# A change to a kernel

A Trainium2 kernel in Tile for eight cores. Each change is traced through the code before it is run; then its result is given, and at the end why.

## The inputs

From the reference program:

~~~python
D_MODEL = 2048
BATCH = 1
SEQ = 512
DEPTH = 1
HEAD_DIM = 64
A_HEADS = 8
A_WIDTH = A_HEADS * HEAD_DIM
DILATED_PAIRS = ((128, 1), (512, 4), (2048, 16))
B_WIDTH = 512
CONV_WIDTH = 31
C_Q_HEADS = 16
C_KV_HEADS = 2
C_WIDTH = C_Q_HEADS * HEAD_DIM
C_WINDOW = 128
MIX_WIDTH = A_WIDTH + B_WIDTH + C_WIDTH
IN_WIDTHS = (A_WIDTH, A_WIDTH, A_WIDTH,
             B_WIDTH, B_WIDTH,
             C_WIDTH, C_KV_HEADS * HEAD_DIM, C_KV_HEADS * HEAD_DIM)
IN_WIDTH = sum(IN_WIDTHS)
D_FF = -(-(8 * D_MODEL) // (3 * 256)) * 256
BLOCK = 128
EPS = 1e-6
kernel_name = "hybrid_dilated_conformer_swa_sink_block"
_drawn_inputs = setup_float32
def setup_float32(seed: int = 0) -> dict:
    key = jax.random.key(0)
    ks = jax.random.split(key, 17)
    f32 = jnp.float32
    nrm = lambda k, shp: jax.random.normal(k, shp, dtype=f32)
    return {
        "x": nrm(ks[0], (BATCH, SEQ, D_MODEL)),
        "norm1_g": 1.0 + 0.02 * nrm(ks[1], (DEPTH, D_MODEL)),
        "w_in": nrm(ks[2], (DEPTH, D_MODEL, IN_WIDTH)) * D_MODEL ** -0.5,
        "a_q_g": 1.0 + 0.02 * nrm(ks[3], (DEPTH, HEAD_DIM)),
        "a_k_g": 1.0 + 0.02 * nrm(ks[4], (DEPTH, HEAD_DIM)),
        "conv_w": nrm(ks[5], (DEPTH, CONV_WIDTH, B_WIDTH)) * CONV_WIDTH ** -0.5,
        "conv_b": 0.02 * nrm(ks[6], (DEPTH, B_WIDTH)),
        "conv_ln_g": 1.0 + 0.02 * nrm(ks[7], (DEPTH, B_WIDTH)),
        "conv_ln_b": 0.02 * nrm(ks[8], (DEPTH, B_WIDTH)),
        "c_q_g": 1.0 + 0.02 * nrm(ks[9], (DEPTH, HEAD_DIM)),
        "c_k_g": 1.0 + 0.02 * nrm(ks[10], (DEPTH, HEAD_DIM)),
        "c_sinks": 0.5 * nrm(ks[11], (DEPTH, C_Q_HEADS)),
        "w_out": nrm(ks[12], (DEPTH, MIX_WIDTH, D_MODEL)) * MIX_WIDTH ** -0.5,
        "norm2_g": 1.0 + 0.02 * nrm(ks[13], (DEPTH, D_MODEL)),
        "w_gate": nrm(ks[14], (DEPTH, D_MODEL, D_FF)) * D_MODEL ** -0.5,
        "w_up": nrm(ks[15], (DEPTH, D_MODEL, D_FF)) * D_MODEL ** -0.5,
        "w_down": nrm(ks[16], (DEPTH, D_FF, D_MODEL)) * D_FF ** -0.5,
    }
def setup_float32(seed=0):
    import zlib
    import numpy as np
    out = dict(_drawn_inputs(seed))
    spreads = {}
    factors = {'norm1_g': 6.191,
     'a_q_g': 8.0,
     'a_k_g': 8.0,
     'conv_b': 17.287,
     'conv_ln_g': 35.366,
     'conv_ln_b': 36.42,
     'c_q_g': 8.0,
     'c_k_g': 8.0,
     'c_sinks': 200.0,
     'norm2_g': 12.438}
    for name, (base, spread) in spreads.items():
        noise = np.random.default_rng([zlib.crc32(name.encode()), seed]).standard_normal(out[name].shape)
        drawn = base * np.exp(spread * noise) if base else spread * noise
        out[name] = __import__('jax').numpy.asarray(drawn.astype(out[name].dtype))
    for name, factor in factors.items():
        out[name] = (out[name] * factor).astype(out[name].dtype)
    return out
def setup_inputs():
    return {k: jnp.asarray(v).astype(jnp.bfloat16) for k, v in setup_float32(0).items()}
~~~

## The kernel

This version passes the check below.

~~~python
import contextlib
import numpy as np
import ml_dtypes
import concourse.bass as bass
from concourse import mybir
BF = mybir.dt.bfloat16
F32 = mybir.dt.float32
FR = mybir.dt.float32r
A = mybir.AluOpType
AF = mybir.ActivationFunctionType
AX = mybir.AxisListType
EPS = 1e-6
NEG = -1e30
GROUP = [list(range(8))]
ALL = ("core_a", "core_b", "hbm")
def input_shard_spec():
    return {
        "conv_w": (None, None, ALL),
        "conv_b": (None, ALL),
        "conv_ln_g": (None, ALL),
        "conv_ln_b": (None, ALL),
        "c_sinks": (None, ALL),
        "w_out": (None, None, ALL),
        "norm2_g": (None, ALL),
        "w_gate": (None, None, ALL),
        "w_up": (None, None, ALL),
        "w_down": (None, None, ALL),
    }
def _tables():
    i = np.arange(128)[:, None]
    j = np.arange(128)[None, :]
    ident = (i == j).astype(np.float32)
    ident2 = (i % 64 == np.arange(64)[None, :]).astype(np.float32)
    blk = (i // 64 == j // 64).astype(np.float32) / 64.0
    def mult(dist):
        m = ((dist >= 0) & (dist <= 128)).astype(np.float32)
        m += ((dist >= 0) & (dist % 4 == 0))
        m += ((dist >= 0) & (dist % 16 == 0))
        return m
    mC = [np.where((128 * d + i - j >= 0) & (128 * d + i - j <= 127), 0.0, NEG) for d in (1, 0)]
    ms = [mult(128 * d + i - j) for d in (3, 2, 1, 0)]
    ln = [np.where(m > 0, np.log(np.maximum(m, 1)), NEG).astype(np.float32) for m in ms]
    hi = [m.astype(ml_dtypes.bfloat16).astype(np.float32) for m in ln]
    lo = [np.where(m > 0, a - b, 0.0) for m, a, b in zip(ms, ln, hi)]
    t1 = np.concatenate([ident, ident2, blk], 1)
    t2 = np.concatenate(mC + hi + lo, 1)
    return t1.astype(ml_dtypes.bfloat16), t2.astype(ml_dtypes.bfloat16)
def kernel(tc, ins, outs):
    nc = tc.nc
    V, S, G, T = nc.vector, nc.scalar, nc.gpsimd, nc.tensor
    out = outs[0]
    t1np, t2np = _tables()
    t1d = nc.inline_tensor(t1np, name="tab1")
    t2d = nc.inline_tensor(t2np, name="tab2")
    dep_info = mybir.DependencyInfo(mybir.DependencyClass.Sync, mybir.DependencyReason.DATA)
    def after(a, b):
        tc.add_manual_dep(a.ins, b.ins.name, dep_info)
    cst = tc.sbuf_pool(name="cst", bufs=1)
    main = tc.sbuf_pool(name="main", bufs=1)
    wk = tc.sbuf_pool(name="wk", bufs=2)
    stack = contextlib.ExitStack()
    psp = tc.psum_pool(name="psp", bufs=8)
    order = tc.manual_schedule(engines={mybir.EngineType.Activation, mybir.EngineType.PE, mybir.EngineType.DVE})
    with cst as cp, main as mp, wk as wp, psp as pp, order:
        def bank():
            return pp.tile([128, 512], F32, name="bank", tag="bank")
        def bankb():
            return pp.tile([128, 1024], BF, name="bankb", tag="bank")
        t1 = cp.tile([128, 320], BF, name="t1")
        ident, ident2, blk = t1[:, 0:128], t1[:, 128:192], t1[:, 192:320]
        identr = cp.tile([128, 128], FR, name="identr")
        ones = cp.tile([128, 128], BF, name="ones")
        onesf = cp.tile([128, 128], F32, name="onesf")
        g1 = cp.tile([128, 16], F32, name="g1")
        vec = cp.tile([128, 8], F32, name="vec")
        ckg = cp.tile([128, 64], BF, name="ckg")
        sink = cp.tile([128, 2], BF, name="sink")
        qs = cp.tile([128, 2], F32, name="qs")
        skf = cp.tile([128, 2], F32, name="skf")
        nsk = cp.tile([128, 2], F32, name="nsk")
        wo = mp.tile([128, 2, 8, 256], BF, name="wo")
        wgu = mp.tile([128, 16, 1408], BF, name="wgu")
        xs = mp.tile([128, 4, 256], BF, name="xs")
        mixAB = [mp.tile([128, 256], BF, name=f"mixAB{h}") for h in range(2)]
        mixC = [mp.tile([128, 256], BF, name=f"mixC{h}") for h in range(2)]
        gAB = [mp.tile([128, 8, 256], BF, name=f"gAB{h}") for h in range(2)]
        gC = [mp.tile([128, 8, 256], BF, name=f"gC{h}") for h in range(2)]
        x1 = mp.tile([128, 2, 512], BF, name="x1")
        x1g = [mp.tile([128, 2, 256], BF, name=f"x1g{h}") for h in range(2)]
        gX = [mp.tile([128, 8, 512], BF, name=f"gX{h}") for h in range(2)]
        st1 = [mp.tile([1, 512], F32, name=f"st1{h}") for h in range(2)]
        gst1 = [mp.tile([8, 512], F32, name=f"gst1{h}") for h in range(2)]
        st2 = [mp.tile([1, 256], F32, name=f"st2{h}") for h in range(2)]
        gst2 = [mp.tile([8, 256], F32, name=f"gst2{h}") for h in range(2)]
        RB = [mp.tile([128, 256], F32, name=f"RB{h}") for h in range(2)]
        gA = [[mp.tile([128, 8, 256], BF, name=f"gA0{i}") for i in range(5)], []]
        gL = [mp.tile([128, 4, 256], BF, name="gL0"), None]
        cur = [None, 0]
        def bcast(dst, src, pattern="R p f -> S p R f", sizes=None):
            cc = cur[0]
            s = cc.sems[cur[1]]
            cur[1] += 1
            inc = cc.remote_dma_broadcast_einops(dst, src, remote_sem=s, repeat=pattern, sizes=sizes)
            cc.wait_inc(s, inc, acquire=[dst])
        def sigmoid(dst, src, tmp):
            V.tensor_scalar(tmp, src, -43.0, None, A.max)
            S.activation(tmp, tmp, AF.Exp, scale=-1.0)
            S.activation(tmp, tmp, AF.Ln, bias=1.0)
            S.activation(dst, tmp, AF.Exp, scale=-1.0)
        def fill(g, n):
            r = None
            for _ in range(n):
                r = next(g, None)
            return r
        def drain(g):
            r = None
            for v in g:
                r = v
            return r
        hooks = {}
        def gate_up(hf):
            gx = gX[hf][:].rearrange("p r (m c) -> p (r m) c", m=2)
            def finish(i, pg):
                pgv = pg[:].rearrange("p (t c) -> p t c", t=2)
                np_ = 128 if i < 5 else 64
                gu = wp.tile([128, 2, 256], BF, name="gu")
                if i < 5:
                    V.tensor_tensor(gu[:], pgv, RB[hf][:].unsqueeze(1).to_broadcast([128, 2, 256]), A.mult)
                else:
                    V.tensor_tensor(gu[0:64, 0, :], pg[0:64, 0:256], RB[hf][0:64, :], A.mult)
                    V.tensor_tensor(gu[0:64, 1, :], pg[64:128, 0:256], RB[hf][64:128, :], A.mult)
                sg = wp.tile([128, 256], F32, name="sg", tag="sg")
                sgv = sg[0:np_, :]
                sigmoid(sgv, gu[0:np_, 0, :], sgv)
                yield
                yield
                yield
                yield
                yield
                at = wp.tile([128, 256], BF, name="at")
                V.tensor_tensor(gu[0:np_, 0, :], gu[0:np_, 0, :], gu[0:np_, 1, :], A.mult)
                done = V.tensor_tensor(at[0:np_, :], gu[0:np_, 0, :], sgv, A.mult)
                if i < 5:
                    bcast(gA[hf][i][:], at[:])
                else:
                    bcast(gL[hf][:], at[0:64, :], "R (q a) f -> S (R q) a f", {"a": 4})
                for f in hooks.get((hf, i), ()):
                    after(f, done)
            fin = iter(())
            for i in range(6):
                pg = bank()
                n = 0
                for t in range(2 if i < 5 else 1):
                    c0 = t * 768 + i * 128 if i < 5 else 640
                    for k in range(16):
                        T.matmul(pg[:, t * 256:(t + 1) * 256], wgu[:, k, c0:c0 + 128], gx[:, k, :], start=k == 0, stop=k == 15)
                        n += 1
                        if n % 2 == 0:
                            next(fin, None)
                        yield
                drain(fin)
                fin = finish(i, pg)
            drain(fin)
            yield
        coll = tc.collective(
            replica_groups=GROUP,
            shared_outs=[t[:] for t in gAB + gC + gst1 + gX + gst2 + gA[0] + [gL[0]]],
            sems=18,
        )
        with tc.sbuf_pool(name="early", bufs=1) as ep, coll as cc:
            cur[:] = [cc, 0]
            hT = ep.tile([128, 16, 512], BF, name="hT")
            w = ep.tile([128, 16, 576], BF, name="w")
            t2 = ep.tile([128, 1280], BF, name="t2")
            mskC, mskH, mskL = t2[:, 0:256], t2[:, 256:768], t2[:, 768:1280]
            g1s = ep.tile([16, 128], BF, name="g1s")
            stg = ep.tile([32, 128], BF, name="stg")
            cw = ep.tile([32, 64], BF, name="cw")
            w2 = ep.tile([128, 16], F32, name="w2")
            Wd = ep.tile([128, 16, 64], BF, name="Wd")
            hp = ep.tile([128, 544], BF, name="hp")
            ss = ep.tile([128, 4], F32, name="ss")
            ssp = ep.tile([128, 4], F32, name="ssp")
            msx = ep.tile([128, 4], F32, name="msx")
            e2x = ep.tile([128, 4], F32, name="e2x")
            rs = ep.tile([128, 4], F32, name="rs")
            kss = ep.tile([128, 4], F32, name="kss")
            dgE = ep.tile([128, 4, 128], BF, name="dgE")
            qA = ep.tile([64, 512], FR, name="qA")
            kA = ep.tile([64, 512], FR, name="kA")
            qC = ep.tile([64, 2, 512], FR, name="qC")
            kC = ep.tile([64, 512], FR, name="kC")
            vA = ep.tile([128, 4, 64], BF, name="vA")
            vC = ep.tile([128, 4, 64], BF, name="vC")
            ckn = ep.tile([128, 4, 64], FR, name="ckn")
            xh = [t[:].rearrange("p (r k) c -> p r (k c)", r=2) for t in gX]
            def x(rb, c0, c1):
                return xh[rb // 2][:, rb % 2, c0:c1]
            S.dma_start(out=t1[:], in_=t1d[:, :])
            S.dma_start(out=g1s[:], in_=ins["norm1_g"][0].rearrange("(k p) -> k p", p=128))
            G.memset(stg[:], 0.0)
            G.memset(cw[:], 0.0)
            V.memset(ones[:], 1.0)
            V.memset(onesf[:], 1.0)
            V.memset(hp[:], 0.0)
            pid = nc.sync.partition_id()
            kv = nc.sync.snap(pid // 4)
            xv = ins["x"][0]
            xr = xv.rearrange("(r p) c -> p r c", p=128)
            wi = ins["w_in"][0].rearrange("(k p) c -> p k c", p=128)
            def load_w(c0, off, n, k0=0, k1=16):
                nc.sync.dma_start(out=w[:, k0:k1, c0:c0 + n], in_=wi[:, k0:k1, bass.ds(off, n)])
            def load_x(c0, c1):
                for h in range(2):
                    nc.sync.dma_start(out=xh[h][:, :, c0:c1], in_=xr[:, h * 2:h * 2 + 2, c0:c1])
            load_x(0, 512)
            load_x(512, 1024)
            load_w(0, 1536 + pid * 64, 64, 0, 8)
            load_w(64, 2048 + pid * 64, 64, 0, 8)
            load_x(1024, 1536)
            load_x(1536, 2048)
            load_w(0, 1536 + pid * 64, 64, 8, 16)
            load_w(64, 2048 + pid * 64, 64, 8, 16)
            G.dma_start(out=cw[0:31, :], in_=ins["conv_w"][0])
            G.dma_start(out=sink[:], in_=ins["c_sinks"][0:1, :].to_broadcast([128, 2]))
            G.dma_start(out=stg[0:2, :], in_=ins["norm2_g"][0].rearrange("(k p) -> k p", p=128))
            def small(q, row, c0, nm):
                q.dma_start(out=stg[row:row + 1, c0:c0 + 64], in_=ins[nm][0:1, :])
            small(G, 4, 0, "conv_b")
            small(G, 5, 0, "conv_ln_g")
            small(G, 6, 0, "conv_ln_b")
            load_w(128, 2560 + pid * 128, 128, 0, 8)
            load_w(128, 2560 + pid * 128, 128, 8, 16)
            small(nc.sync, 3, 0, "c_q_g")
            small(nc.sync, 3, 64, "c_q_g")
            small(nc.sync, 2, 0, "a_q_g")
            small(nc.sync, 2, 64, "a_k_g")
            nc.sync.dma_start(out=ckg[:], in_=ins["c_k_g"][0:1, :].to_broadcast([128, 64]))
            load_w(256, 1024 + pid * 64, 64)
            load_w(320, 3712 + kv * 64, 64)
            load_w(384, 3584 + kv * 64, 64)
            load_w(448, pid * 64, 64)
            load_w(512, 512 + pid * 64, 64)
            nc.sync.dma_start(out=t2[:], in_=t2d[:, :])
            wov = ins["w_out"][0]
            nc.sync.dma_start(out=wo[:, 1, :, :], in_=wov[1024:2048, :].rearrange("(r p) c -> p r c", p=128))
            nc.sync.dma_start(out=xs[:], in_=xr[:, :, bass.ds(pid * 256, 256)])
            nc.sync.dma_start(out=wo[0:64, 0, :, :], in_=wov[0:512, :].rearrange("(r p) c -> p r c", p=64))
            nc.sync.dma_start(out=wo[64:128, 0, :, :], in_=wov[512:1024, :].rearrange("(r p) c -> p r c", p=64))
            wgv = ins["w_gate"][0].rearrange("(k p) c -> p k c", p=128)
            wuv = ins["w_up"][0].rearrange("(k p) c -> p k c", p=128)
            gu2 = []
            for kc in range(2):
                k8 = slice(kc * 8, kc * 8 + 8)
                nc.sync.dma_start(out=wgu[:, k8, 0:256], in_=wgv[:, k8, 0:256])
                gu2.append(nc.sync.dma_start(out=wgu[:, k8, 768:1024], in_=wuv[:, k8, 0:256]))
            gu2 = []
            for kc in range(4):
                k4 = slice(kc * 4, kc * 4 + 4)
                gu2.append(nc.sync.dma_start(out=wgu[:, k4, 256:704], in_=wgv[:, k4, 256:704]))
                gu2.append(nc.sync.dma_start(out=wgu[:, k4, 1024:1408], in_=wuv[:, k4, 256:640]))
            gu2.append(nc.sync.dma_start(out=wgu[:, :, 704:768], in_=wuv[:, :, 640:704]))
            def paced(inst, n=1):
                for _ in range(n):
                    if gu2:
                        after(gu2.pop(0), inst)
            S.preload_act_table_set("natural_log_exp_and_others")
            pv = bankb()
            T.transpose(pv[:, 0:16], g1s[:, :], ident[0:16, 0:16])
            V.tensor_copy(g1[:], pv[:, 0:16])
            ug = bank()
            for c in range(4):
                for j in range(2):
                    pb = bankb()
                    for i in range(2):
                        k = c * 4 + j * 2 + i
                        for rb in range(4):
                            T.transpose(pb[:, i * 512 + rb * 128:i * 512 + (rb + 1) * 128], x(rb, k * 128, (k + 1) * 128), ident)
                    for i in range(2):
                        k = c * 4 + j * 2 + i
                        if i == 0:
                            V.tensor_scalar(hT[:, k, :], pb[:, 0:512], g1[:, k:k + 1], None, A.mult)
                        else:
                            S.activation(hT[:, k, :], pb[:, 512:1024], AF.Copy, scale=g1[:, k:k + 1])
                if c < 3:
                    V.scalar_tensor_tensor(x(3, c * 512, c * 512 + 512), x(3, c * 512, c * 512 + 512), 1.0, x(3, c * 512, c * 512 + 512), A.mult, A.mult,
                                           accum_out=ssp[:, c:c + 1])
                if c == 1:
                    for k in range(8):
                        T.matmul(ug[:], w[:, k, 0:128], hT[:, k, :], start=k == 0, stop=False)
            S.activation(x(0, 0, 2048), x(0, 0, 2048), AF.Square, accum_out=ss[:, 0:1])
            V.scalar_tensor_tensor(x(1, 0, 2048), x(1, 0, 2048), 1.0, x(1, 0, 2048), A.mult, A.mult, accum_out=ss[:, 1:2])
            def row_stats(h):
                c = slice(h * 2, h * 2 + 2)
                V.tensor_scalar(msx[:, c], ss[:, c], 1.0 / 2048, EPS, A.mult, A.add)
                S.activation(rs[:, c], msx[:, c], AF.Ln)
                S.activation(rs[:, c], rs[:, c], AF.Exp, scale=-0.5)
                V.tensor_scalar(e2x[:, c], msx[:, c], EPS, None, A.mult)
                V.tensor_tensor(dgE[:, c, :], ident.unsqueeze(1).to_broadcast([128, 2, 128]), e2x[:, c].unsqueeze(2).to_broadcast([128, 2, 128]), A.mult)
            row_stats(0)
            for k in range(8, 16):
                T.matmul(ug[:], w[:, k, 0:128], hT[:, k, :], start=False, stop=k == 15)
            def proj(c0, n0, n1):
                ps = bank()
                for k in range(16):
                    yield T.matmul(ps[:, 0:n1 - n0], w[:, k, c0:c0 + 128], hT[:, k, n0:n1], start=k == 0, stop=k == 15)
                yield ps
            def vck(h2):
                pr = bank()
                prv = pr[:, 0:384].rearrange("p (b c) -> p b c", b=2)
                for b in range(2):
                    rb = h2 * 2 + b
                    for k in range(16):
                        yield T.matmul(prv[:, b, :], hT[:, k, rb * 128:(rb + 1) * 128], w[:, k, 256:448], start=k == 0, stop=k == 15)
                yield prv
            def conv(h):
                yp = bank()
                for i in range(16):
                    yield T.matmul(yp[0:64, 0:256], Wd[:, i, :], hp[:, h * 256 + 2 * i:h * 256 + 2 * i + 256], start=i == 0, stop=i == 15)
                yield yp
            pc = proj(128, 0, 512)
            fill(pc, 8)
            tp_ = bankb()
            T.transpose(tp_[0:64, 32:64], cw[:, :], ident[0:32, 0:32])
            T.transpose(tp_[:, 0:32], stg[:, :], ident[0:32, 0:32])
            V.tensor_scalar(w2[0:64, :], tp_[0:64, 32:64:2], 1.0, None, A.mult)
            V.tensor_scalar(w2[64:128, :], tp_[0:64, 33:64:2], 1.0, None, A.mult)
            G.tensor_tensor(Wd[:], ident2.unsqueeze(1).to_broadcast([128, 16, 64]),
                            w2[:].unsqueeze(2).to_broadcast([128, 16, 64]), A.mult)
            V.tensor_copy(vec[:], tp_[:, 0:8])
            wb = {}
            def gate_a(h):
                c = slice(h * 256, h * 256 + 256)
                dgR = wa.tile([128, 2, 128], F32, name="dgR", tag="f1k", bufs=4)
                V.tensor_tensor(dgR[:], ident.unsqueeze(1).to_broadcast([128, 2, 128]), rs[:, h * 2:h * 2 + 2].unsqueeze(2).to_broadcast([128, 2, 128]), A.mult)
                rsb = bank()
                T.matmul(rsb[:, 0:256], onesf[:], dgR[:].rearrange("p a b -> p (a b)"), start=True, stop=True)
                RSB = wa.tile([128, 256], F32, name="RSB", tag="f1k", bufs=4)
                S.copy(RSB[:], rsb[:, 0:256])
                ugs = wa.tile([128, 256], F32, name="ugs", tag="f1k", bufs=4)
                V.tensor_tensor(ugs[:], ug[:, c], RSB[:], A.mult)
                th = wa.tile([64, 256], F32, name="th", tag="t64")
                sigmoid(th[:], ugs[64:128, :], th[:])
                wb[h] = ugs, th
            def gate_b(h):
                ugs, th = wb.pop(h)
                V.tensor_tensor(hp[0:64, 30 + h * 256:30 + h * 256 + 256], th[:], ugs[0:64, :], A.mult)
                a, b = (0, 286) if h == 0 else (285, 543)
                V.tensor_copy(hp[64:128, a:b], hp[0:64, a + 1:b + 1])
            wa = stack.enter_context(tc.sbuf_pool(name="wa", bufs=2, reuse_waits="tile"))
            gate_a(0)
            S.activation(x(2, 0, 2048), x(2, 0, 2048), AF.Square, accum_out=ss[:, 2:3])
            V.scalar_tensor_tensor(x(3, 1536, 2048), x(3, 1536, 2048), 1.0, x(3, 1536, 2048), A.mult, A.mult, accum_out=ssp[:, 3:4])
            V.tensor_reduce(ss[:, 3:4], ssp[:], AX.X, A.add)
            fill(pc, 8)
            psC = fill(pc, 1)
            V.tensor_scalar(qs[:], vec[:, 2:4], 0.125, None, A.mult)
            V.tensor_copy(identr[:], ident)
            V.tensor_copy(skf[:], sink[:])
            V.tensor_scalar(nsk[:], sink[:], -1.0, None, A.mult)
            gate_b(0)
            def sq_of(ps, c):
                sq = wa.tile([128, 256], BF, name="sq")
                S.activation(sq[:], ps[:, c], AF.Square)
                return sq
            def norm_stat(sq, h):
                mp_ = bank()
                T.matmul(mp_[:, 0:256], ones[:], dgE[:, h * 2:h * 2 + 2, :].rearrange("p a b -> p (a b)"), start=True, stop=False)
                T.matmul(mp_[:, 0:256], blk, sq[:], start=False, stop=True)
                r = wa.tile([128, 256], F32, name="qr", tag="f1k", bufs=4)
                S.activation(r[:], mp_[:, 0:256], AF.Ln)
                S.activation(r[:], r[:], AF.Exp, scale=-0.5)
                return r
            def qC_norm(h, r):
                c = slice(h * 256, h * 256 + 256)
                for e in range(2):
                    hs = slice(e * 64, e * 64 + 64)
                    V.scalar_tensor_tensor(qC[:, e, c], psC[hs, c], qs[hs, 1:2], r[hs, :], A.mult, A.mult)
            def qkA_norm(h, ps, r):
                c = slice(h * 256, h * 256 + 256)
                V.scalar_tensor_tensor(qA[:, c], ps[0:64, 0:256], qs[0:64, 0:1], r[0:64, :], A.mult, A.mult)
                V.scalar_tensor_tensor(kA[:, c], ps[64:128, 0:256], vec[64:128, 2:3], r[64:128, :], A.mult, A.mult)
            def ck_norm(h2, prv):
                for b in range(2):
                    rb = h2 * 2 + b
                    ks = wa.tile([128, 64], BF, name="ks")
                    S.activation(ks[:], prv[:, b, 128:192], AF.Square, accum_out=kss[:, rb:rb + 1])
                kh = kss[:, h2 * 2:h2 * 2 + 2]
                V.scalar_tensor_tensor(kh, kh, 1.0 / 64, e2x[:, h2 * 2:h2 * 2 + 2], A.mult, A.add)
                S.activation(kh, kh, AF.Ln)
                S.activation(kh, kh, AF.Exp, scale=-0.5)
                for b in range(2):
                    rb = h2 * 2 + b
                    V.scalar_tensor_tensor(ckn[:, rb, :], prv[:, b, 128:192], kss[:, rb:rb + 1], ckg[:], A.mult, A.mult)
            def ck_T(h2):
                kp = bank()
                for b in range(2):
                    T.matmul(kp[0:64, b * 128:(b + 1) * 128], ckn[:, h2 * 2 + b, :], identr[:], start=True, stop=True)
                S.copy(kC[:, h2 * 256:h2 * 256 + 256], kp[0:64, 0:256])
            def v_copy(h2, prv):
                for b in range(2):
                    rb = h2 * 2 + b
                    V.tensor_scalar(vC[:, rb, :], prv[:, b, 64:128], rs[:, rb:rb + 1], None, A.mult)
                    V.tensor_scalar(vA[:, rb, :], prv[:, b, 0:64], rs[:, rb:rb + 1], None, A.mult)
            ys = {}
            def conv_stat(h, yp):
                y = wa.tile([64, 256], BF, name="y")
                ysq = wa.tile([64, 256], BF, name="ysq", bufs=1)
                V.tensor_scalar(y[:], yp[0:64, 0:256], vec[0:64, 4:5], None, A.add)
                V.tensor_tensor(ysq[:], y[:], y[:], A.mult)
                ys[h] = y, ysq
            def conv_send(h):
                sp = bank()
                for j, t in enumerate(ys[h]):
                    T.matmul(sp[0:1, j * 256:(j + 1) * 256], ones[0:64, 0:1], t[:], start=True, stop=True)
                S.copy(st1[h][:], sp[0:1, :])
                bcast(gst1[h][:], st1[h][:], "R p f -> S (R p) f")
            ln = {}
            def ln_a(h):
                mu = bank()
                T.matmul(mu[0:64, :], onesf[0:8, 0:64], gst1[h][:], start=True, stop=True)
                mus = wa.tile([64, 256], F32, name="mus", tag="t64")
                var = wa.tile([64, 256], F32, name="var", tag="t64")
                V.tensor_scalar(mus[:], mu[0:64, 0:256], 1.0 / 512, None, A.mult)
                V.tensor_tensor(var[:], mus[:], mus[:], A.mult)
                V.scalar_tensor_tensor(var[:], mu[0:64, 256:512], 1.0 / 512, var[:], A.mult, A.subtract)
                V.tensor_scalar(var[:], var[:], 0.0, EPS, A.max, A.add)
                S.activation(var[:], var[:], AF.Ln)
                S.activation(var[:], var[:], AF.Exp, scale=-0.5)
                ln[h] = mus, var
            def ln_b(h):
                mus, var = ln[h]
                V.tensor_tensor(mus[:], ys[h][0][:], mus[:], A.subtract)
                V.tensor_tensor(mus[:], mus[:], var[:], A.mult)
                V.tensor_scalar(mus[:], mus[:], vec[0:64, 5:6], vec[0:64, 6:7], A.mult, A.add)
                sigmoid(var[:], mus[:], var[:])
            def ln_c(h):
                mus, var = ln[h]
                V.tensor_tensor(mixAB[h][64:128, :], mus[:], var[:], A.mult)
                bcast(gAB[h][64:128, :, :], mixAB[h][64:128, :])
            class Unit:
                def __init__(self, qb, dil):
                    self.qb, self.dil = qb, dil
                    self.H = 1 if dil else 2
                    self.k0 = 0 if dil else max(qb - 1, 0)
                    self.nk = (qb + 1 - self.k0) * 128
                def scores(self):
                    qb, nk, k0 = self.qb, self.nk, self.k0
                    self.sp = sp = bank()
                    if self.dil:
                        T.matmul(sp[:, 0:nk], ident, mskH[:, 512 - nk:512], start=True, stop=False)
                        T.matmul(sp[:, 0:nk], ident, mskL[:, 512 - nk:512], start=False, stop=False)
                        T.matmul(sp[:, 0:nk], qA[:, qb * 128:(qb + 1) * 128], kA[:, 0:nk], start=False, stop=True)
                        return
                    for h in range(2):
                        T.matmul(sp[:, h * nk:(h + 1) * nk], ident, mskC[:, 256 - nk:256], start=h == 0, stop=False, skip_group_check=True)
                    for h in range(2):
                        T.matmul(sp[:, h * nk:(h + 1) * nk], qC[:, h, qb * 128:(qb + 1) * 128], kC[:, k0 * 128:k0 * 128 + nk],
                                 start=False, stop=h == 1, skip_group_check=True)
                def exps(self):
                    H, nk, tag = self.H, self.nk, "CA"[self.dil]
                    spv = self.sp[:, 0:H * nk].rearrange("p (h c) -> p h c", h=H)
                    negM = wa.tile([128, H], F32, name="negM" + tag)
                    V.tensor_reduce(negM[:], spv, AX.X, A.max, negate=True)
                    if not self.dil:
                        V.tensor_tensor(negM[:], negM[:], nsk[:], A.min)
                        self.es = es = wa.tile([128, H], F32, name="es")
                        V.tensor_tensor(es[:], negM[:], skf[:], A.add)
                    self.P = wa.tile([128, H, 512 // H], BF, name="P" + tag, tag="P", bufs=3)
                    self.den = wa.tile([128, H], F32, name="den" + tag)
                    for h in range(H):
                        S.activation(self.P[:, h, 0:nk], spv[:, h, :], AF.Exp, bias=negM[:, h:h + 1], accum_out=self.den[:, h:h + 1])
                    if not self.dil:
                        S.activation(es[:], es[:], AF.Exp)
                def diag(self):
                    H, den = self.H, self.den
                    if not self.dil:
                        V.tensor_tensor(den[:], den[:], self.es[:], A.add)
                    V.reciprocal(den[:], den[:])
                    self.dg = wa.tile([128, H, 128], BF, name="dg" + "CA"[self.dil])
                    for h in range(H):
                        V.tensor_scalar(self.dg[:, h, :], ident, den[:, h:h + 1], None, A.mult)
                def turn(self):
                    H, nkb = self.H, self.nk // 128
                    tp = bank()
                    for kb in range(nkb):
                        for h in range(H):
                            o = (kb * H + h) * 128
                            T.matmul(tp[:, o:o + 128], self.P[:, h, kb * 128:(kb + 1) * 128], self.dg[:, h, :], start=True, stop=True)
                    self.pT = wa.tile([128, 512], BF, name="pT" + "CA"[self.dil], tag="pT", bufs=3)
                    n = nkb * H * 128
                    if self.dil:
                        paced(V.tensor_copy(self.pT[:, 0:n], tp[:, 0:n]))
                    else:
                        paced(S.copy(self.pT[:, 0:n], tp[:, 0:n]))
                def values(self, op):
                    n, H, nkb = self.H * 128, self.H, self.nk // 128
                    c = (self.qb % 2) * n
                    vv = vA if self.dil else vC
                    for kb in range(nkb):
                        T.matmul(op[0:64, c:c + n], vv[:, self.k0 + kb, :], self.pT[:, kb * n:kb * n + n], start=kb == 0, stop=kb == nkb - 1)
            def outC(hf, op):
                opv = op[0:64, :].rearrange("p (b h c) -> p h b c", b=2, h=2)
                for h in range(2):
                    V.tensor_copy(mixC[hf][h * 64:h * 64 + 64, :].rearrange("p (b c) -> p b c", b=2), opv[:, h])
                bcast(gC[hf][:], mixC[hf][:])
            def outA(hf, op):
                V.tensor_copy(mixAB[hf][0:64, :], op[0:64, 0:256])
                bcast(gAB[hf][0:64, :, :], mixAB[hf][0:64, :])
            po = {}
            def o_windowed(hf):
                p = po[hf] = bank()
                for m in range(2):
                    pm = p[:, m * 256:(m + 1) * 256]
                    for b in range(2):
                        T.matmul(pm[:, b * 128:(b + 1) * 128], xs[:, hf * 2 + b, m * 128:(m + 1) * 128], ident, start=m + b == 0, stop=False, skip_group_check=True)
                for m in range(2):
                    pm = p[:, m * 256:(m + 1) * 256]
                    for k in range(8):
                        yield T.matmul(pm, wo[:, 1, k, m * 128:(m + 1) * 128], gC[hf][:, k, :], start=False, stop=False, skip_group_check=True)
            def o_rest(hf):
                for m in range(2):
                    pm = po[hf][:, m * 256:(m + 1) * 256]
                    for k in range(8):
                        yield T.matmul(pm, wo[:, 0, k, m * 128:(m + 1) * 128], gAB[hf][:, k, :], start=False, stop=m == 1 and k == 7, skip_group_check=True)
            def x1_send(hf):
                pv_ = po[hf][:].rearrange("p (m c) -> p m c", m=2)
                i_ = V.tensor_tensor(x1g[hf][:], pv_, vec[:, 0:2].unsqueeze(2).to_broadcast([128, 2, 256]), A.mult)
                bcast(gX[hf][:], x1g[hf][:].rearrange("p m r -> p (m r)"))
                sq1 = wp.tile([128, 512], BF, name="sq1", bufs=1)
                S.activation(sq1[:], po[hf][:], AF.Square)
                S.copy(x1[:, :, hf * 256:hf * 256 + 256], pv_)
                return sq1
            def x1_stat(hf, sq1):
                sps = bank()
                for m in range(2):
                    T.matmul(sps[0:1, 0:256], ones[:, 0:1], sq1[:, m * 256:(m + 1) * 256], start=m == 0, stop=m == 1)
                V.tensor_copy(st2[hf][:], sps[0:1, 0:256])
                bcast(gst2[hf][:], st2[hf][:], "R p f -> S (R p) f")
            def rb_tile(hf):
                rs2 = bank()
                T.matmul(rs2[:, 0:256], onesf[0:8, :], gst2[hf][:], start=True, stop=True)
                rt = wp.tile([128, 256], F32, name="rt", tag="sg")
                V.tensor_scalar(rt[:], rs2[:, 0:256], 1.0 / 2048, EPS, A.mult, A.add)
                S.activation(rt[:], rt[:], AF.Ln)
                S.activation(RB[hf][:], rt[:], AF.Exp, scale=-0.5)
            c0_ = slice(0, 256)
            c1_ = slice(256, 512)
            cv0, cv1 = conv(0), conv(1)
            v0, v1 = vck(0), vck(1)
            a0, a1 = proj(448, 0, 256), proj(448, 256, 512)
            sqc = sq_of(psC, c0_)
            fill(v0, 16)
            r = norm_stat(sqc, 0)
            yp = fill(cv0, 17)
            prv = fill(v0, 17)
            conv_stat(0, yp)
            qC_norm(0, r)
            ck_norm(0, prv)
            conv_send(0)
            psA = fill(a0, 17)
            sqa = sq_of(psA, c0_)
            row_stats(1)
            ck_T(0)
            C = [Unit(qb, False) for qb in range(4)]
            D = [Unit(qb, True) for qb in range(4)]
            C[0].scores()
            C[1].scores()
            C[0].exps()
            r = norm_stat(sqa, 0)
            v_copy(0, prv)
            C[1].exps()
            qkA_norm(0, psA, r)
            fill(v1, 8)
            C[0].diag()
            C[0].turn()
            fill(v1, 8)
            D[0].scores()
            D[1].scores()
            C[1].diag()
            C[1].turn()
            op = bank()
            C[0].values(op)
            D[0].exps()
            D[1].exps()
            fill(v1, 8)
            C[1].values(op)
            outC(0, op)
            D[0].diag()
            D[0].turn()
            prv1 = fill(v1, 9)
            ln_a(0)
            D[1].diag()
            D[1].turn()
            op = bank()
            D[0].values(op)
            fill(a1, 8)
            D[1].values(op)
            outA(0, op)
            ln_b(0)
            psA1 = fill(a1, 9)
            ck_norm(1, prv1)
            sqc = sq_of(psC, c1_)
            sqa = sq_of(psA1, c0_)
            ln_c(0)
            r = norm_stat(sqc, 1)
            qC_norm(1, r)
            gate_a(1)
            ck_T(1)
            v_copy(1, prv1)
            oc0 = o_windowed(0)
            fill(oc0, 8)
            r = norm_stat(sqa, 1)
            gate_b(1)
            qkA_norm(1, psA1, r)
            fill(oc0, 8)
            yp = fill(cv1, 17)
            conv_stat(1, yp)
            drain(o_rest(0))
            sq1 = x1_send(0)
            conv_send(1)
            C[2].scores()
            C[3].scores()
            x1_stat(0, sq1)
            C[2].exps()
            C[3].exps()
            D[2].scores()
            C[2].diag()
            C[2].turn()
            D[2].exps()
            op = bank()
            C[2].values(op)
            C[3].diag()
            C[3].turn()
            C[3].values(op)
            outC(1, op)
            D[3].scores()
            gl = gate_up(0)
            fill(gl, 10)
            rb_tile(0)
            D[3].exps()
            D[2].diag()
            D[2].turn()
            fill(gl, 8)
            op = bank()
            D[2].values(op)
            D[3].diag()
            fill(gl, 4)
            D[3].turn()
            ln_a(1)
            fill(gl, 8)
            D[3].values(op)
            outA(1, op)
            ln_b(1)
            fill(gl, 20)
            ln_c(1)
            oc1 = o_windowed(1)
            fill(gl, 10)
            drain(oc1)
            fill(gl, 24)
            drain(o_rest(1))
            sq1 = x1_send(1)
            fill(gl, 10)
            x1_stat(1, sq1)
            fill(gl, 30)
            rb_tile(1)
            drain(gl)
            stack.close()
        with tc.sbuf_pool(name="late", bufs=1, reuse_waits="tile") as lp:
            gA[1] = [lp.tile([128, 8, 256], BF, name=f"gA1{i}") for i in range(5)]
            gL[1] = lp.tile([128, 4, 256], BF, name="gL1")
            gO = [lp.tile([128, 8, 256], BF, name=f"gO{i}") for i in range(4)]
            wd = lp.tile([128, 8, 5, 256], BF, name="wd")
            wdl = lp.tile([128, 4, 256], BF, name="wdl")
            wdv = ins["w_down"][0].rearrange("(r f) c -> r f c", r=8)
            for r in range(8):
                i_ = r // 2
                hooks.setdefault((1, i_), []).extend([
                    nc.sync.dma_start(out=wd[:, r, :, :], in_=wdv[r, 0:640, :].rearrange("(i p) c -> p i c", p=128)),
                    nc.sync.dma_start(out=wdl[r * 16:r * 16 + 16, :, :], in_=wdv[r, 640:704, :].rearrange("(p a) c -> p a c", a=4))])
            hooks.clear()
            coll2 = tc.collective(
                replica_groups=GROUP,
                shared_outs=[t[:] for t in gA[1] + [gL[1]] + gO],
                sems=10,
            )
            with coll2 as cc:
                cur[:] = [cc, 0]
                drain(gate_up(1))
                for rb in range(4):
                    hf, r0 = rb // 2, (rb % 2) * 128
                    pd = bank()
                    n = 0
                    for i in range(5):
                        for r_ in range(8):
                            T.matmul(pd[:, 0:256], gA[hf][i][:, r_, r0:r0 + 128], wd[:, r_, i, :], start=n == 0, stop=False)
                            n += 1
                    for m in range(2):
                        T.matmul(pd[:, m * 128:(m + 1) * 128], x1[:, m, rb * 128:(rb + 1) * 128], ident, start=False, stop=False)
                    for a in range(4):
                        T.matmul(pd[:, 0:256], gL[hf][:, a, r0:r0 + 128], wdl[:, a, :], start=False, stop=a == 3)
                    ob = wp.tile([128, 256], BF, name="ob")
                    V.tensor_copy(ob[:], pd[:, 0:256])
                    bcast(gO[rb][:], ob[:])
                    nc.sync.dma_start(out=out[0, rb * 128:(rb + 1) * 128, :].rearrange("p (r c) -> p r c", r=8), in_=gO[rb][:])
~~~

## The check

Each version is built for the chip and then run in the instruction-level simulator with its race detector on. The run must end, and the outputs must be finite and agree with the reference within bounds. A version can fail by a data race, a semaphore race, a deadlock, NaN or inf, wrong values, a read of memory that it has not written, or a refusal by the build. The simulator fills memory that was never written with NaN and refuses most reads of bytes that still belong to an earlier tile. Tile gives a tile its slot at its first write; tiles of one tag take their slots in the order in which the code first writes them, while other ready work may be reordered; a deadlock over slots is found when the kernel is built.

## Change 1, to the kernel above

~~~diff
--- before.py
+++ after.py
@@ -60,8 +60,7 @@
     wk = tc.sbuf_pool(name="wk", bufs=2)
     stack = contextlib.ExitStack()
     psp = tc.psum_pool(name="psp", bufs=8)
-    order = tc.manual_schedule(engines={mybir.EngineType.Activation, mybir.EngineType.PE, mybir.EngineType.DVE})
-    with cst as cp, main as mp, wk as wp, psp as pp, order:
+    with cst as cp, main as mp, wk as wp, psp as pp:
         def bank():
             return pp.tile([128, 512], F32, name="bank", tag="bank")
         def bankb():
@@ -193,9 +192,9 @@
             vA = ep.tile([128, 4, 64], BF, name="vA")
             vC = ep.tile([128, 4, 64], BF, name="vC")
             ckn = ep.tile([128, 4, 64], FR, name="ckn")
-            xh = [t[:].rearrange("p (r k) c -> p r (k c)", r=2) for t in gX]
+            xh = wgu[:].rearrange("p k c -> p (k c)")[:, 0:8192].rearrange("p (r c) -> p r c", r=4)
             def x(rb, c0, c1):
-                return xh[rb // 2][:, rb % 2, c0:c1]
+                return xh[:, rb, c0:c1]
             S.dma_start(out=t1[:], in_=t1d[:, :])
             S.dma_start(out=g1s[:], in_=ins["norm1_g"][0].rearrange("(k p) -> k p", p=128))
             G.memset(stg[:], 0.0)
@@ -211,9 +210,9 @@
             def load_w(c0, off, n, k0=0, k1=16):
                 nc.sync.dma_start(out=w[:, k0:k1, c0:c0 + n], in_=wi[:, k0:k1, bass.ds(off, n)])
             def load_x(c0, c1):
-                for h in range(2):
-                    nc.sync.dma_start(out=xh[h][:, :, c0:c1], in_=xr[:, h * 2:h * 2 + 2, c0:c1])
-            load_x(0, 512)
+                nc.sync.dma_start(out=xh[:, :, c0:c1], in_=xr[:, :, c0:c1])
+            load_x(0, 256)
+            load_x(256, 512)
             load_x(512, 1024)
             load_w(0, 1536 + pid * 64, 64, 0, 8)
             load_w(64, 2048 + pid * 64, 64, 0, 8)
@@ -250,12 +249,12 @@
             wgv = ins["w_gate"][0].rearrange("(k p) c -> p k c", p=128)
             wuv = ins["w_up"][0].rearrange("(k p) c -> p k c", p=128)
             gu2 = []
-            for kc in range(2):
+            for kc in (1, 0):
                 k8 = slice(kc * 8, kc * 8 + 8)
                 nc.sync.dma_start(out=wgu[:, k8, 0:256], in_=wgv[:, k8, 0:256])
                 gu2.append(nc.sync.dma_start(out=wgu[:, k8, 768:1024], in_=wuv[:, k8, 0:256]))
             gu2 = []
-            for kc in range(4):
+            for kc in (3, 2, 1, 0):
                 k4 = slice(kc * 4, kc * 4 + 4)
                 gu2.append(nc.sync.dma_start(out=wgu[:, k4, 256:704], in_=wgv[:, k4, 256:704]))
                 gu2.append(nc.sync.dma_start(out=wgu[:, k4, 1024:1408], in_=wuv[:, k4, 256:640]))
~~~

### Trace

1. The diff, hunk by hunk.
 - `order = tc.manual_schedule(...)` and its entry in the `with` go; Activation, PE and DVE instructions are no longer pinned to written order.
 - `xh` stops being two views of `gX[0]`, `gX[1]` and becomes one view of `wgu`: flat elements 0 to 8191 per partition, shaped `[128, 4, 2048]`. `x(rb, c0, c1)` indexes it with `rb` directly.
 - `load_x` becomes one DMA over all four row blocks; the first 512 columns are split into two calls of 256.
 - The first gate/up weight loads run with `kc` in (1, 0), the second with `kc` in (3, 2, 1, 0). They write `wgu`.
 - No semaphore, tag, PSUM bank or collective slot is added.

2. Shape and bounds of the new view. `wgu` is `[128, 16, 1408]`, 22528 elements per partition. The merge of `k c` is contiguous, and 8192 splits as 4 x 2048. The DMA source `xr[:, :, c0:c1]` is `[128, 4, n]` and the destination `xh[:, :, c0:c1]` is `[128, 4, n]`. Every access stays inside the tile with the partition in dim 0. Calls (0,256), (256,512), (512,1024), (1024,1536), (1536,2048) cover all columns. This closes as legal.

3. Space. `wgu` and `gX` were both allocated already and neither is resized, so no SBUF growth results.

4. Which weight rows does x lie on? One `k` row of `wgu` is 1408 elements, so x fills rows 0 to 4 (0 to 7039) and columns 0 to 1151 of row 5 (7040 to 8191).
 - `rb=0` starts at flat 0: row 0, column 0.
 - `rb=3`, columns 0 to 127, is flat 6144 to 6271: row 4 (starts at 5632), columns 512 to 639.

5. Which weight DMAs cover those bytes?
 - First loop: `kc=1` writes rows 8 to 15, clear of x. `kc=0` writes rows 0 to 7, columns 0:256 and 768:1024, over x.
 - Second loop: `kc=3` writes rows 12 to 15 and `kc=2` rows 8 to 11, both clear. `kc=1` writes rows 4 to 7, columns 256:704 and 1024:1408, which hits rows 4 and 5 of x. `kc=0` writes rows 0 to 3 with the same columns, over x.
 - The last load writes `wgu[:, :, 704:768]` over all 16 rows, x included.
 The reversed order puts the overlapping chunks late among the loads.

6. Does being late among the loads put them after the readers of x? Tile derives read-after-write and write-after-read from the access history as the code is traced. The written order is: the `load_x` calls and the `w`, `t2`, `wo` and `xs` loads; then both weight loops into `wgu`; then `def paced`; then `T.transpose(pb[...], x(rb, k * 128, (k + 1) * 128), ident)`. All readers of x stand below the weight loads. At the trace of a weight DMA, the earlier accesses on those bytes are only the `load_x` writes, so the DMA is ordered after `load_x`. At the trace of a transpose, the latest writer of its bytes is a weight DMA, so the transpose is made to wait for that DMA. The order needed, weights after the x readers, is not what this text expresses. In the old code x was in `gX`, whose next writer is `bcast(gX[hf][:], ...)`, written after every x reader.

7. First trip of the transpose loop. `c=0, j=0, i=0, k=0, rb=0` reads row 0, columns 0:128. Its latest writer is `wgu[:, 0:8, 0:256]` from `wgv`. Taken alone, this transpose would run after that load and see gate weights instead of x: finite wrong numbers. The same trip with `rb=3` reads row 4, columns 512:640, last written by `wgu[:, 4:8, 256:704]`, the second-loop `kc=1` gate load.

8. When may that `kc=1` gate load run? After the second loop and the tail append, `gu2` holds: kc3 gate, kc3 up, kc2 gate, kc2 up, kc1 gate, kc1 up, kc0 gate, kc0 up, tail. `paced(inst)` does `after(gu2.pop(0), inst)`, and `after(a, b)` records a `Sync` edge holding `a` behind `b`. The calls come from `turn`, in order C[0], C[1], D[0], D[1], C[2], C[3], D[2], D[3]. The fifth pop, kc1 gate, is therefore held behind C[2]'s `S.copy(self.pT..., tp...)`.

9. What does that copy need? C[2]'s `tp` matmuls need `P` and `dg`, thus `scores`, thus `qC` and `kC`. Those come from `psC = proj(128, 0, 512)` and the `ckn` projections, each contracting over `hT[:, k, :]` for all 16 `k`. `hT[:, 0, :]` is written from `pb[:, 0:512]`, which includes the `rb=3` transpose of step 7. The chain closes: transpose of x(3, 0:128) waits for the kc1 gate DMA; that DMA waits for C[2]'s copy; that copy waits for `hT`, thus for the transpose.

10. Could the removed `manual_schedule` dissolve the ring? Freer ordering only permutes ready work; every link in the ring is a data edge or the explicit `Sync` edge, so no choice of order makes any member ready. Could the old code have had the same ring? There the transposes read `gX`, which no weight DMA writes, so the DMA waited on the copy and nothing before the copy waited on the DMA.

11. Other members. kc1 up (behind C[3]), kc0 gate (D[2]) and kc0 up (D[3]) form the same ring: row 0, columns 256:704, for example, serves x(0, 256:704). The tail DMA is never popped, since eight turns consume eight entries; it also covers x.

12. Remaining places. The in-place squares (`S.activation(x(0, 0, 2048), ...)` and the `scalar_tensor_tensor` calls) write into `wgu` after the weight loads in trace order, so weights for `gate_up` would be overwritten as well. With `gX` freed of x, `bcast(gX[hf][:], ...)` has fewer earlier accesses; that is harmless.

13. Weighing. Two faults follow from the same text: x is overwritten in trace order (wrong values), and the paced DMAs form a cycle with the x readers. The cycle is met first and holds on every schedule, because every link in the ring is a data edge or the explicit `Sync` edge; wrong values would need the run to end. The forecast is a deadlock, found while the kernel is scheduled or as a stalled run.

Verdict before the run: it deadlocks (chance of passing: 4 in 100).

### Result

The version deadlocked.

~~~text
concourse.bass_interp.DeadlockException: Deadlock detected!
Core 0, ins I-223, InstDMACopy from kernel.py::259 deadlocked waiting for instruction I-567, InstTensorCopy from kernel.py::494 to complete in instruction I-223
Core 0, ins I-224, InstDMACopy from kernel.py::260 deadlocked waiting for instruction I-595, InstTensorCopy from kernel.py::494 to complete in instruction I-224
Core 0, ins I-225, InstDMACopy from kernel.py::259 deadlocked waiting for instruction I-628, InstTensorCopy from kernel.py::492 to complete in instruction I-225
Core 0, ins I-226, InstDMACopy from kernel.py::260 deadlocked waiting for instruction I-654, InstTensorCopy from kernel.py::492 to complete in instruction I-226
Core 0, ins I-227, InstDMACopy from kernel.py::259 deadlocked waiting for instruction I-862, InstTensorCopy from kernel.py::494 to complete in instruction I-227
Core 0, ins I-228, InstDMACopy from kernel.py::260 deadlocked waiting for instruction I-882, InstTensorCopy from kernel.py::494 to complete in instruction I-228
Core 0, ins I-229, InstDMACopy from kernel.py::259 deadlocked waiting for instruction I-923, InstTensorCopy from kernel.py::492 to complete in instruction I-229
Core 0, ins I-230, InstDMACopy from kernel.py::260 deadlocked waiting for instruction I-949, InstTensorCopy from kernel.py::492 to complete in instruction I-230
Core 0, ins I-239, InstMatmult from kernel.py::277 deadlocked waiting for instruction I-229, InstDMACopy from kernel.py::259 to complete in instruction I-239
Core 0, ins I-240, InstMatmult from kernel.py::277 deadlocked waiting for instruction I-230, InstDMACopy
~~~

## Trying a fix

Steps 6 and 11 found it: I-239 and I-240, line 277 transposes, wait for line 259's I-229 and line 260's I-230, held behind I-923 and I-949. The message is cut. Repair: write every `wgu` weight load below the last use of `x`, squares included, keeping the paced edges.

~~~diff
--- before.py
+++ after.py
@@ -247,17 +247,4 @@
             nc.sync.dma_start(out=wo[0:64, 0, :, :], in_=wov[0:512, :].rearrange("(r p) c -> p r c", p=64))
             nc.sync.dma_start(out=wo[64:128, 0, :, :], in_=wov[512:1024, :].rearrange("(r p) c -> p r c", p=64))
-            wgv = ins["w_gate"][0].rearrange("(k p) c -> p k c", p=128)
-            wuv = ins["w_up"][0].rearrange("(k p) c -> p k c", p=128)
-            gu2 = []
-            for kc in (1, 0):
-                k8 = slice(kc * 8, kc * 8 + 8)
-                nc.sync.dma_start(out=wgu[:, k8, 0:256], in_=wgv[:, k8, 0:256])
-                gu2.append(nc.sync.dma_start(out=wgu[:, k8, 768:1024], in_=wuv[:, k8, 0:256]))
-            gu2 = []
-            for kc in (3, 2, 1, 0):
-                k4 = slice(kc * 4, kc * 4 + 4)
-                gu2.append(nc.sync.dma_start(out=wgu[:, k4, 256:704], in_=wgv[:, k4, 256:704]))
-                gu2.append(nc.sync.dma_start(out=wgu[:, k4, 1024:1408], in_=wuv[:, k4, 256:640]))
-            gu2.append(nc.sync.dma_start(out=wgu[:, :, 704:768], in_=wuv[:, :, 640:704]))
             def paced(inst, n=1):
                 for _ in range(n):
@@ -352,4 +339,17 @@
             V.scalar_tensor_tensor(x(3, 1536, 2048), x(3, 1536, 2048), 1.0, x(3, 1536, 2048), A.mult, A.mult, accum_out=ssp[:, 3:4])
             V.tensor_reduce(ss[:, 3:4], ssp[:], AX.X, A.add)
+            wgv = ins["w_gate"][0].rearrange("(k p) c -> p k c", p=128)
+            wuv = ins["w_up"][0].rearrange("(k p) c -> p k c", p=128)
+            gu2 = []
+            for kc in (1, 0):
+                k8 = slice(kc * 8, kc * 8 + 8)
+                nc.sync.dma_start(out=wgu[:, k8, 0:256], in_=wgv[:, k8, 0:256])
+                gu2.append(nc.sync.dma_start(out=wgu[:, k8, 768:1024], in_=wuv[:, k8, 0:256]))
+            gu2 = []
+            for kc in (3, 2, 1, 0):
+                k4 = slice(kc * 4, kc * 4 + 4)
+                gu2.append(nc.sync.dma_start(out=wgu[:, k4, 256:704], in_=wgv[:, k4, 256:704]))
+                gu2.append(nc.sync.dma_start(out=wgu[:, k4, 1024:1408], in_=wuv[:, k4, 256:640]))
+            gu2.append(nc.sync.dma_start(out=wgu[:, :, 704:768], in_=wuv[:, :, 640:704]))
             fill(pc, 8)
             psC = fill(pc, 1)
~~~

Transposes and squares now depend only on `load_x`, and the weight loads wait for those uses, so the ring opens and `gate_up` reads only weights from `wgu`. `gu2` is filled before the first `turn`. No space or semaphore count changes. The main risk is the removed manual order, whose effects the deadlock would have hidden. The matmuls' operands become ready in written order, so a pass is likelier. Chance of passing: 77 in 100.

The patched version passed the check.

The run confirms that moving the block cures the fault for the check; the patched version was not run on a chip. "Transposes and squares now depend only on `load_x`" is false: the transposes also need `ident`, and the squares wait for the transposes. Loads into only rows 8 to 15 touch no x and could stay above. "Ready in written order" is false too: `kc=3` loads before `kc=0`, yet `gate_up` reads from `k=0`.

## Why change 1 failed

Tile takes data dependencies from the order in which the code writes accesses to the same bytes. A load must therefore be written below the last use of the old contents of the bytes that it refills. If it is written above a reader of them, that reader waits for the load, and a manual edge that holds the load behind something that needs the reader closes a ring. Written below the reader, the same edge is harmless, as in the patched version. Before the change x lay in `gX`, which no weight DMA writes, so the same placement and the same paced edges were harmless.

On a chip. The build stops while the instructions are being ordered, so no program exists and nothing reaches a chip.

The trace in hindsight. Steps 6 to 9 decided it, and what they say of the ring holds: the x readers stand below the loads, the fifth pop is held behind C[2]'s copy, and that copy needs `hT`. The matmul edges that the message prints run through the `kc=0` gate and up loads, which step 11 listed as other members. Step 6 is wrong that in the old code the next writer of `gX` after the loads of x is `bcast(gX[hf][:], ...)`: the in-place squares write `gX` before it. That does not touch the ring.

The second fault, in steps 7 and 12 (transposes reading gate weights, squares overwriting weights), was never reached. The patched version does not have it, since every weight load on x's bytes follows the last access to x there. The patched version still lacks `manual_schedule` and passes, so its removal did not make the ring, as step 10 argued.

To carry over. When a buffer is moved onto a tile that later loads refill, check that each load that overlaps the buffer's bytes is written below every access to the old contents there. Where one is written above a reader, the reader gets the new data; follow any manual dependency on that load back to see whether it also needs the reader, which makes a deadlock.
